# A change to a kernel

A Trainium2 kernel in raw Bass. Each change is traced through the code before it is run; then its result is given, and at the end why.

## The inputs

From the reference program:

~~~python
D_MODEL = 1024
BATCH = 1
SEQ = 512
DEPTH = 2
DEC_BATCH = 1
DEC_SEQ = 64
PAST_LEN = 1024
CHUNK = 64
N_MIXERS = 2
EXPAND = 2
D_INNER = EXPAND * D_MODEL
MEM_LEN = 256
MEM_HEADS = 4
MEM_HD = 128
MEM_W = MEM_HEADS * MEM_HD
SB_HEADS = 12
SB_HD = 128
SB_W = SB_HEADS * SB_HD
SB_BLOCK = 128
SWA_HEADS = 24
SWA_KV_HEADS = 3
SWA_GROUP = SWA_HEADS // SWA_KV_HEADS
SWA_HD = 64
SWA_W = SWA_HEADS * SWA_HD
SWA_KV_W = SWA_KV_HEADS * SWA_HD
WINDOW = 128
NUM_BUCKETS = 32
MAX_DISTANCE = 128
EPS = 1e-6
NEG_INF = -1e30
N_A = (DEPTH + 1) // 2
N_B = DEPTH // 2
IN_A = 3 * SB_W + MEM_W + D_INNER
IN_B = SWA_W + 2 * SWA_KV_W + MEM_W + D_INNER
kernel_name = 'hybrid_stickbreak_swa_stream_step'
_drawn_inputs = setup_inputs
def setup_inputs(seed: int = 0) -> dict:
    key = jax.random.key(seed)
    ks = jax.random.split(key, 20)
    f32 = jnp.float32
    nrm = lambda k, shp, s=1.0: (jax.random.normal(k, shp, f32) * s)
    return {
        'x_prompt': nrm(ks[0], (BATCH, SEQ, D_MODEL)),
        'x_sample': nrm(ks[1], (DEC_BATCH, DEC_SEQ, D_MODEL)),
        'mem_prompt': nrm(ks[2], (BATCH, MEM_LEN, D_MODEL)),
        'cache_sb_k': nrm(ks[3], (N_A, DEC_BATCH, PAST_LEN, SB_HEADS, SB_HD)),
        'cache_sb_v': nrm(ks[4], (N_A, DEC_BATCH, PAST_LEN, SB_HEADS, SB_HD)),
        'cache_swa_k': nrm(ks[5], (N_B, DEC_BATCH, WINDOW, SWA_KV_HEADS, SWA_HD)),
        'cache_swa_v': nrm(ks[6], (N_B, DEC_BATCH, WINDOW, SWA_KV_HEADS, SWA_HD)),
        'cache_mem_k': nrm(ks[7], (DEPTH, DEC_BATCH, MEM_LEN, MEM_HEADS, MEM_HD)),
        'cache_mem_v': nrm(ks[8], (DEPTH, DEC_BATCH, MEM_LEN, MEM_HEADS, MEM_HD)),
        'pre_norm': 1.0 + nrm(ks[9], (DEPTH, D_MODEL), 0.05),
        'post_norm': 1.0 + nrm(ks[10], (DEPTH, D_MODEL), 0.05),
        'mem_norm': 1.0 + nrm(ks[11], (DEPTH, D_MODEL), 0.05),
        'w_in_a': nrm(ks[12], (N_A, D_MODEL, IN_A), D_MODEL ** -0.5),
        'w_in_b': nrm(ks[13], (N_B, D_MODEL, IN_B), D_MODEL ** -0.5),
        'w_mem_kv': nrm(ks[14], (DEPTH, D_MODEL, 2 * MEM_W), D_MODEL ** -0.5),
        'w_out': nrm(ks[15], (DEPTH, D_INNER, D_MODEL), D_INNER ** -0.5),
        'rel_bias': nrm(ks[16], (NUM_BUCKETS, SWA_HEADS), 0.5),
        'sinks': nrm(ks[17], (N_B, SWA_HEADS), 0.5),
    }
def setup_inputs(seed=0):
    import zlib
    import numpy as np
    out = dict(_drawn_inputs(seed))
    spreads = {}
    factors = {'sinks': 8.0}
    for name, (base, spread) in spreads.items():
        noise = np.random.default_rng([zlib.crc32(name.encode()), seed]).standard_normal(out[name].shape)
        drawn = base * np.exp(spread * noise) if base else spread * noise
        out[name] = __import__('jax').numpy.asarray(drawn.astype(out[name].dtype))
    for name, factor in factors.items():
        out[name] = (out[name] * factor).astype(out[name].dtype)
    return out
~~~

## The kernel

This version passes the check below. Parts that the changes do not touch are left out, as marked.

~~~python
import math
from contextlib import ExitStack
import numpy as np
import concourse.bass as bass
from concourse import mybir
F32 = mybir.dt.float32
F32R = mybir.dt.float32r
ALU = mybir.AluOpType
ACT = mybir.ActivationFunctionType
AX = mybir.AxisListType
P = 128
D = 1024
KT = D // P
SEQ, DEC = 512, 64
SLOTS = 4
NT = SEQ // P
TOK = SEQ + DEC
HALF = TOK // 2
PAST = 1024
PT = PAST // P
SBH, SBD = 12, 128
MH, MD, MEM = 4, 128, 256
SWH, SWN, SWD = 24, 3, 64
WIN = 128
SWT = SWH * SWD // P
UT = 16
# ... lines 27 to 30 left out
W_MEM = [0, 0]
W_SB = 8
W_MIX_MEM = [W_SB + 4 * SBH, 0]
W_OUT = [W_MIX_MEM[0] + 2 * MH, 0]
W_MEM[1] = W_OUT[0] + 2 * KT
W_KV = W_MEM[1] + 8
W_SWA = W_KV + 3
W_MIX_MEM[1] = W_SWA + 2 * SWT
W_OUT[1] = W_MIX_MEM[1] + 2 * MH
# ... lines 40 to 42 left out
PAST_COL = 1024
NEW_COL = 1792
# ... lines 45 to 50 stand in the diff
def bucket_table():
# ... lines 52 to 60 left out
def build(nc, x_prompt, x_sample, mem_prompt, cache_sb_k, cache_sb_v, cache_swa_k, cache_swa_v, cache_mem_k,
# ... lines 62 to 65 left out
    with ctx:
        base = [(nc.sbuf_base + 31) // 32 * 32]
        def place(name, shape, at, dt=F32):
            return nc.alloc_sbuf_tensor_at(name, [P, *shape], dt, offset=at)
        def take(name, shape, dt=F32):
            at = base[0]
            base[0] += (4 * math.prod(shape) + 31) // 32 * 32
            return place(name, shape, at, dt)
# ... lines 74 to 79 stand in the diff
        ul_at = base[0]
        u_lo = take("u_lo", [UT, TOK], F32R)
        w_at = base[0]
        wst = take("w_stage", [SLOTS, KT, P])
        w_lo = place("w_lo", [SLOTS, KT, P], w_at, F32R)
        w_hi = take("w_hi", [SLOTS, KT, P], F32R)
# ... lines 86 to 91 left out
        g_pre, g_post, g_mem = [gains[:, c, :, :] for c in range(3)]
# ... lines 93 to 96 left out
        yT = place("yT", [KT, TOK], h_at)
        x_in = place("x_in", [NT + 1, D], u_at)
        y_tok = place("y_tok", [NT + 1, D], u_at)
        mkT = take("mem_kT", [MH, MEM])
        mvtok = take("mem_v_tok", [2, MH * MD])
        norm_at = base[0]
        sq = take("square", [2, TOK])
        acc = take("square_sum", [TOK])
        rs = take("rstd", [TOK])
        tmp = take("norm_tmp", [2, TOK])
        norm_end = max(base[0], norm_at + 8 * SB_COLS)
        rest = norm_end
        def overlay(names, at):
            out = []
            for name, shape, dt in names:
                out.append(place(name, shape, at, dt))
                at += 4 * math.prod(shape)
            assert at <= nc.sbuf_top
# ... lines 115 to 121 stand in the diff
             ("sb_past_kT", [PT, P], F32), ("sb_e", [SB_COLS], F32), ("silu", [TOK], F32)], rest)
        tail = 12 * TOK * 4
# ... lines 124 to 127 left out
        mq, prob, pT, mzs, bias = overlay(
# ... lines 129 to 138 left out
        ps = ctx.enter_context(nc.psum_tensor("ps", [P, 8, 512], F32))
# ... lines 140 to 147 left out
        w_hi_done, w_lo_done, proj_done = sem("w_hi_done"), sem("w_lo_done"), sem("proj_done")
        mem_in, mem_sum, mem_ln, mem_rstd, mem_scaled = [sem(n) for n in (
            "mem_in", "mem_sum", "mem_ln", "mem_rstd", "mem_scaled")]
        mem_t, mh_hi_done, mh_lo_done, memkv_sb, memtok_t, memtok_sb, mem_stored = [sem(n) for n in (
            "mem_t", "mh_hi_done", "mh_lo_done", "memkv_sb", "memtok_t", "memtok_sb", "mem_stored")]
        x_loaded, x_t, x_act, x_dve = sem("x_loaded"), sem("x_t"), sem("x_act"), sem("x_dve")
        sq_done, sq_sum, ssum, rs_ln, rstd = [sem(n) for n in ("sq_done", "sq_sum", "ssum", "rs_ln", "rstd")]
        h_f32, h_hi_done, h_lo_done, y_norm, x_new = [sem(n) for n in (
            "h_f32", "h_hi_done", "h_lo_done", "y_norm", "x_new")]
        tile_sb, pad_zero, k4_sb = sem("tile_sb"), sem("pad_zero"), sem("k4_sb")
        z_ready, abs_done, exp1_done, ln_done, sp_done, sp_masked, sp_hi_done, sp_lo_done = [sem(n) for n in (
            "z_ready", "abs_done", "exp1_done", "ln_done", "sp_done", "sp_masked", "sp_hi_done", "sp_lo_done")]
        carry_step, carry_hi_done, carry_lo_done, arg_ready, a_done, a_masked, o_ready = [sem(n) for n in (
            "carry_step", "carry_hi_done", "carry_lo_done", "arg_ready", "a_done", "a_masked", "o_ready")]
        t4_ready, t5_ready, t4_free, t5_free = sem("t4_ready"), sem("t5_ready"), sem("t4_free"), sem("t5_free")
        kc_in, vc_in, k_stored, v_stored = sem("kc_in"), sem("vc_in"), sem("k_stored"), sem("v_stored")
        tanh_done, silu_done, u_mul, u_hi_done, u_lo_done = [sem(n) for n in (
            "tanh_done", "silu_done", "u_mul", "u_hi_done", "u_lo_done")]
# ... lines 166 to 168 left out
        pt_ready, pt_sb, att_o = sem("pt_ready"), sem("pt_sb"), sem("att_o")
        mc_in, mv_in, mc_t, mc_sb, aq_sb = sem("mc_in"), sem("mv_in"), sem("mc_t"), sem("mc_sb"), sem("aq_sb")
        y_sb, y_t, y_t_sb, y_stored = sem("y_sb"), sem("y_t"), sem("y_t_sb"), sem("y_stored")
# ... lines 172 to 179 left out
        SB_W = SBH * SBD
        Z_A = 3 * SB_W + MH * MD
# ... lines 182 to 184 left out
        def _(sp):
            def load_w(w, turn, src, row, col):
                if w >= SLOTS:
                    sp.wait_ge(proj_done, 2 * (w - SLOTS + 1) + 2 * SLOTS * turn)
                sp.dma_start(wst[:, w % SLOTS, :, :], wtile(src, row, col)).then_inc(w_loaded[w % SLOTS], 16)
# ... lines 190 to 240 left out
            sp.dma_start(bias_full[:, 0:64, 192:256].rearrange("h q k -> q h k"),
                         negs[64:128, :].rearrange("q (h k) -> q h k", h=SWH)).then_inc(bm_out, 16)
            sp.dma_start(bias_full[:, 64:128, 0:64].rearrange("h q k -> q h k"),
                         negs[64:128, :].rearrange("q (h k) -> q h k", h=SWH)).then_inc(bm_out, 16)
# ... lines 245 to 259 stand in the diff
                    mv_in, 16)
# ... lines 261 to 300 left out
        def _(pool):
# ... lines 302 to 321 left out
            def split_lo(w, turn=0):
                pool.wait_ge(w_hi_done, w + 1 + SLOTS * turn)
                if w:
                    pool.wait_ge(w_lo_done, w + SLOTS * turn)
                else:
                    pool.wait_ge(neg_set, 1)
# ... lines 328 to 338 stand in the diff
                    pool.dma_start(op[0, 0].rearrange("(t p) h d -> p t h d", p=P)[:, :, h, :],
# ... lines 340 to 368 left out
            with pool.Fori(1, SBH - 1) as g:
                head(g)
# ... lines 371 to 389 stand in the diff
            pool.wait_ge(kvt_sb, 5)
            for n, (op, os_, cache) in enumerate(((o_swa_kp, o_swa_ks, cache_swa_k), (o_swa_vp, o_swa_vs, cache_swa_v))):
# ... lines 392 to 397 left out
            with pool.Fori(0, SWT // 2 - 1) as ip:
                for n in range(4):
                    split_lo(W_SWA + 3 + n, ip)
# ... lines 401 to 407 stand in the diff
        @block.tensor
        def _(pe):
            def mm(out, lhs, rhs, start, stop=True):
                return nc.tensor.matmul(out, lhs, rhs, start=start, stop=stop, skip_group_check=True)
            def three(out, lhs, rhs, start):
# ... lines 413 to 419 stand in the diff
                    for fs, fv in free:
                        pe.wait_ge(fs, fv)
# ... lines 422 to 429 stand in the diff
                return nc.tensor.transpose(out, in_, ident[0:rows, 0:rows])
# ... lines 431 to 447 stand in the diff
                        pe.wait_ge(memkv_sb, 8 * l + m - 1)
                    elif l:
                        pe.wait_ge(y_sb, 16)
# ... lines 451 to 458 stand in the diff
                        for m in range(MH):
                            last = transpose(ps[:, 2 + 2 * c + t, m * P:(m + 1) * P], src[:, m, t * P:(t + 1) * P])
                        last.then_inc(memtok_t, 1)
# ... lines 462 to 472 left out
            for t in range(NT + 1):
                n = P if t < NT else DEC
                for c in range(2):
                    if t == 0:
                        pe.wait_ge(bv_sb, 1)
                    if t:
                        pe.wait_ge((x_act, x_dve)[c], t)
# ... lines 480 to 489 stand in the diff
                pe.wait_ge(t5_free, 2 * g + 1)
                if not is_first(g):
                    pe.wait_ge(u_mul, 2 * g - 1)
# ... lines 493 to 558 left out
            def after(s, n):
                return [(half, [(s, n + half)]) for half in range(2)]
# ... lines 561 to 583 left out
            with pe.Fori(1, SBH - 1) as g:
                head(g)
# ... lines 586 to 591 stand in the diff
                pe.wait_ge(p_ready, 5 * j + 5)
                if not is_first(j):
                    pe.wait_ge(pt_sb, 3 * j)
# ... lines 595 to 600 left out
                bank, c0, n = (4, 0, DEC) if window else (2, 256, P)
                transpose(ps[0:n, bank, c0:c0 + DEC], prob[0:DEC, buf, NT, P:P + n], DEC)
                transpose(ps[:, bank, c0 + DEC:c0 + 2 * DEC], prob[0:DEC, buf, NT, 0:P], DEC).then_inc(pt_ready, 1)
            def mem_mixer(l):
                J = [0, MH + SWH][l]
                w = W_MIX_MEM[l]
                f0 = UT * l + 12
                def scores(m):
                    j = J + m
# ... lines 610 to 618 stand in the diff
                           t % 2 == 0).then_inc(s_ready, 1)
                def values(m):
                    j = J + m
                    pe.wait_ge(pt_sb, 3 * j + 3)
# ... lines 623 to 628 left out
                    for c in range(2):
                        last = mm(ps[:, 2, 448:512], mvs[:, c, m * MD:(m + 1) * MD],
# ... lines 631 to 641 stand in the diff
                            last = transpose(ps[:, 3 + c, m * MEM + t * P:m * MEM + (t + 1) * P],
# ... lines 643 to 646 left out
                for m in range(MH):
# ... lines 648 to 671 stand in the diff
            project(W_KV + 2, 0, after(kv_sb, 3))
# ... lines 673 to 752 left out
        def _(act):
            def split_hi(w, turn=0):
                s = w % SLOTS
                act.wait_ge(w_loaded[s], 16 * (w // SLOTS + 1) + 16 * turn)
                nc.scalar.activation(w_hi[:, s, :, :], wst[:, s, :, :], ACT.Copy).then_inc(w_hi_done, 1)
            def mem_norm_rows(l):
                act.wait_ge(mem_in, 16 * (l + 1))
                for t in range(2):
                    if l or t:
                        act.wait_ge(mem_sum, 2 * l + t)
                    nc.scalar.activation(mvT[:, :, :].rearrange("p m n -> p (m n)"), mt[:, t, :], ACT.Square,
                                         accum_out=mstat[:, t:t + 1]).then_inc(mem_sum, 1)
                act.wait_ge(mem_sum, 2 * l + 2)
                nc.scalar.activation(mstat[:, 0:2], mstat[:, 0:2], ACT.Ln, bias=eps[:, :], scale=1.0 / D).then_inc(
                    mem_ln, 1)
                act.wait_ge(mem_ln, l + 1)
# ... lines 769 to 782 stand in the diff
                    act.wait_ge(ssum, 2 * n + half + 1)
                    nc.scalar.activation(rs[:, cols], ps[:, half, 0:HALF], ACT.Ln, bias=eps[:, :],
                                         scale=1.0 / D).then_inc(rs_ln, 1)
                for half in range(2):
# ... lines 787 to 803 stand in the diff
                    if not is_first(f):
                        act.wait_ge(u_lo_done, f)
                    nc.scalar.activation(zbuf[:, half * HALF:(half + 1) * HALF], ps[:, 6 + half, 0:HALF], ACT.Tanh,
                                         scale=0.5).then_inc(tanh_done, 1)
# ... lines 808 to 814 left out
            for t in range(NT + 1):
                n = P if t < NT else DEC
                act.wait_ge(x_t, 2 * t + 1)
                nc.scalar.activation(xT[:, 0:4, t * P:t * P + n],
                                     ps[:, 0, :].rearrange("p (k n) -> p k n", k=4)[:, :, 0:n],
# ... lines 820 to 829 stand in the diff
                    if not is_first(g):
# ... lines 831 to 838 left out
            def sb_weights(g):
                for grp, (c0, c1) in enumerate(SB_GROUP):
                    act.wait_ge(arg_ready, 2 * g + grp + 1)
                    nc.scalar.activation(e[:, c0:c1], flat[:, c0:c1], ACT.Exp).then_inc(a_done, 1)
            def past_keys(h):
                for c, (bank, s, free) in enumerate(((5, t5_ready, t5_free), (4, t4_ready, t4_free))):
# ... lines 845 to 852 stand in the diff
                w = W_SB + 3
# ... lines 854 to 879 left out
            def probs_out(j, window):
                act.wait_ge(pt_ready, 3 * j + 1)
                nc.scalar.activation(pT[:, 0:SEQ], ps[:, 3, :], ACT.Copy).then_inc(pt_sb, 1)
                if window:
                    act.wait_ge(pt_ready, 3 * j + 3)
                    nc.scalar.activation(pT[:, SEQ + DEC:2 * SEQ], ps[:, 4, DEC:512], ACT.Copy).then_inc(pt_sb, 1)
                    nc.scalar.activation(pT[0:DEC, SEQ:SEQ + DEC], ps[0:DEC, 4, 0:DEC], ACT.Copy).then_inc(pt_sb, 1)
                else:
                    act.wait_ge(pt_ready, 3 * j + 2)
                    nc.scalar.activation(pT[:, SEQ:2 * SEQ], ps[:, 4, :], ACT.Copy).then_inc(pt_sb, 1)
                    act.wait_ge(pt_ready, 3 * j + 3)
                    nc.scalar.activation(pT[:, 2 * SEQ:2 * SEQ + 2 * DEC], ps[:, 2, 256:256 + 2 * DEC],
                                         ACT.Copy).then_inc(pt_sb, 1)
# ... lines 893 to 910 left out
            def out_tiles(l):
                for m in range(KT):
                    for c in range(2):
                        w = W_OUT[l] + 2 * m + c
                        if w + 2 < W_END:
                            split_hi(w + 2)
                    act.wait_ge(y_sb, 16 * l + 2 * m + 2)
# ... lines 918 to 931 stand in the diff
            for n, (r, c) in enumerate(((0, 0), (64, 0), (0, 1))):
                for a in range(2):
                    nc.scalar.activation(kdup[a * 64:a * 64 + 64, n, SEQ:SEQ + P],
                                         ps[r:r + 64, 5, c * P:(c + 1) * P], ACT.Copy).then_inc(kc_dup, 1)
            def swa_tile(ip, b, last=False):
# ... lines 937 to 939 left out
                for a in range(2):
                    exps(j + a, a, False, True)
                    act.wait_ge(neg_max, j + a + 1)
                    nc.scalar.activation(stat[:, a, 3, 0:5], stat[:, a, 1, 0:5], ACT.Exp,
# ... lines 944 to 952 stand in the diff
            split_hi(W_SWA + 2)
            act.wait_ge(mem_stored, 2 * 32)
# ... lines 955 to 963 left out
        def _(dve):
            V = nc.vector
            def mem_norm_rows(l):
                dve.wait_ge(mem_rstd, l + 1)
                for t in range(2):
                    V.tensor_scalar(mt[:, t, :], mt[:, t, :], mstat[:, 2 + t:3 + t], None, ALU.mult).then_inc(
# ... lines 970 to 977 stand in the diff
                    for t in range(2):
                        dve.wait_ge(memtok_t, 4 * l + 2 * c + t + 1)
                        V.tensor_copy(dst[:, t, :], ps[:, 2 + 2 * c + t, :]).then_inc(memtok_sb, 1)
            def add_squares(n):
                for k in range(KT):
                    dve.wait_ge(sq_done, KT * n + k + 1)
                    if k == 0:
                        if n:
                            dve.wait_ge(ssum, 2 * n)
                        V.tensor_copy(acc[:, :], sq[:, 0, :]).then_inc(sq_sum, 1)
                    else:
                        dve.wait_ge(sq_sum, KT * n + k)
                        V.tensor_tensor(acc[:, :], acc[:, :], sq[:, k % 2, :], ALU.add).then_inc(sq_sum, 1)
            def pre_scale(l):
                dve.wait_ge(rstd, 4 * l + 2)
                def lower(k):
                    dve.wait_ge(h_hi_done, KT * l + k + 1)
                    V.tensor_tensor(h_lo[:, k, :], tmp[:, k % 2, :], h_hi[:, k, :].bitcast(F32),
                                    ALU.subtract).then_inc(h_lo_done, 1)
                for k in range(KT):
                    if k >= 2:
                        dve.wait_ge(h_lo_done, KT * l + k - 1)
                    V.scalar_tensor_tensor(out=tmp[:, k % 2, :], in0=xT[:, k, :], scalar=g_pre[:, l, k:k + 1],
                                           in1=rs[:, :], op0=ALU.mult, op1=ALU.mult).then_inc(h_f32, 1)
                    if k:
                        lower(k - 1)
                lower(KT - 1)
            def post_scale(l):
                dve.wait_ge(rstd, 4 * l + 4)
                for k in range(KT):
                    if k >= 2:
                        dve.wait_ge(x_new, KT * l + k - 1)
                    V.scalar_tensor_tensor(out=tmp[:, k % 2, :], in0=yT[:, k, :], scalar=g_post[:, l, k:k + 1],
                                           in1=rs[:, :], op0=ALU.mult, op1=ALU.mult).then_inc(y_norm, 1)
            dve.wait_ge(ident_done, 5)
            V.tensor_copy(suffix[:, :], tmp[:, 0, P:2 * P]).then_inc(const_r, 1)
            V.tensor_copy(minus[:, :], tmp[:, 0, 0:P]).then_inc(const_r, 1)
            V.memset(eps[:, :], EPS).then_inc(const_r, 1)
            dve.wait_ge(gain_t, 1)
            V.tensor_copy(gains[:, :, :, :].rearrange("p c l k -> p (c l k)"), ps[:, 0, 0:48]).then_inc(const_r, 1)
# ... lines 1018 to 1038 stand in the diff
                dve.wait_ge(ln_done, 2 * g + grp + 1)
                V.scalar_tensor_tensor(out=e[:, c0:c1], in0=flat[:, c0:c1], scalar=0.0, in1=e[:, c0:c1], op0=ALU.max,
                                       op1=ALU.add).then_inc(sp_done, 1)
# ... lines 1042 to 1072 left out
            def new_values(h):
                dve.wait_ge(t5_ready, 2 * h + 2)
                if not is_first(h):
                    dve.wait_ge(v_stored, 32 * h)
                V.tensor_copy(vtok[:, 0:NT, :].rearrange("p t n -> p (t n)"), ps[:, 5, :]).then_inc(t5_free, 1)
# ... lines 1078 to 1085 stand in the diff
                                           op0=ALU.add, op1=ALU.mult).then_inc(silu_done, 1)
            def gate(f, at, o_sem, o_n, o_prompt, o_sample, zbuf):
                dve.wait_ge(silu_done, 2 * f + 2)
                for n, (o, cols) in enumerate(((o_prompt, slice(0, SEQ)), (o_sample, slice(SEQ, TOK)))):
                    dve.wait_ge(o_sem, o_n - 1 + n)
                    V.scalar_tensor_tensor(out=zbuf[:, cols], in0=o, scalar=0.5, in1=zbuf[:, cols], op0=ALU.mult,
                                           op1=ALU.mult).then_inc(u_mul, 1)
                dve.wait_ge(u_hi_done, f + 1)
                if is_first(f):
# ... lines 1095 to 1104 stand in the diff
            evac(w + 1, 0, kT)
# ... lines 1106 to 1128 left out
            g = SBH - 1
# ... lines 1130 to 1138 stand in the diff
                if window:
# ... lines 1140 to 1147 left out
                for t in range(NT + 1):
                    n = P if t < NT else DEC
                    c0, c1 = (P if window and t == 0 else 0), (192 if window and t == NT else MEM)
                    V.tensor_scalar(prob[0:n, buf, t, c0:c1], prob[0:n, buf, t, c0:c1], stat[0:n, buf, 4, t:t + 1],
                                    None, ALU.mult).then_inc(p_ready, 1)
            def mem_mixer(l):
# ... lines 1154 to 1160 stand in the diff
                    dve.wait_ge(s_ready, 5 * j + NT)
# ... lines 1162 to 1176 left out
            def out_tiles(l):
                n = 2 * l + 1
                for m in range(KT):
# ... lines 1180 to 1197 stand in the diff
            V_KV = W_KV
            for c in range(3):
                for half in range(2):
                    cols = slice(half * HALF, (half + 1) * HALF)
                    dve.wait_ge(proj_done, 2 * (V_KV + c) + half + 1)
                    bank = ps[:, 6 + half, 0:HALF]
                    for n, (r, tile) in enumerate(((0, 0), (64, 0), (0, 1))):
                        if tile == c:
                            for a in range(2):
                                end = min(cols.stop, SEQ)
                                dst = kdup[a * 64:a * 64 + 64, n, cols.start:end]
# ... lines 1209 to 1219 left out
            def biased(i, j, a):
# ... lines 1221 to 1235 left out
                V.tensor_scalar(stat[:, a, 1, 0:5], stat[:, a, 0, 0:5], sink[:, bass.ds(2 * i + a, 1)], -1.0,
                                ALU.max, ALU.mult).then_inc(neg_max, 1)
            def swa_tile(ip, b, last=False):
                w, j, f = W_SWA + 1 + 2 * b, 4 * ip + (MH + 2 * b), 2 * ip + (UT + b)
# ... lines 1240 to 1247 stand in the diff
                gate(f, i, att_o, 4 * i + (2 * MH + 4), ps[:, 5, :], ps[:, 2, 448:512], mzs)
# ... lines 1249 to 1252 left out
            swa_tile(SWT // 2 - 1, 0)
            swa_tile(SWT // 2 - 1, 1, True)
            mem_mixer(1)
            out_tiles(1)
            post_scale(1)
            for t in range(NT + 1):
                n = P if t < NT else DEC
                for c in range(2):
                    dve.wait_ge(y_t, 2 * t + c + 1)
# ... lines 1262 to 1280 left out
~~~

## The check

Each version is built for the chip and then run in the instruction-level simulator with its race detector on. The run must end, and the outputs must be finite and agree with the reference within bounds. A version can fail by a data race, a semaphore race, a deadlock, NaN or inf, wrong values, a read of memory that it has not written, or a refusal by the build. The simulator fills memory that was never written with NaN and refuses most reads of bytes that still belong to an earlier tile.

## Change 1, to the kernel above

~~~diff
--- before.py
+++ after.py
@@ -45,6 +45,8 @@
 SB_COLS = NEW_COL + DEC
 SB_GROUP = [(0, 1024), (1024, SB_COLS)]
 DIAG = [[(0, P), (512, P), (896, P)], [(1536, P), (NEW_COL, DEC)]]
+OUT_BANK = [6, 2]
+MEM_BANK = [[2, 3, 4, 5], [0, 1, 4, 5]]
 REL = 384
 def is_first(g):
     return isinstance(g, int) and g == 0
@@ -74,6 +76,7 @@
         xT = take("xT", [KT, TOK])
         h_at = base[0]
         h_hi = take("h_hi", [KT, TOK], F32R)
+        hl_at = base[0]
         h_lo = take("h_lo", [KT, TOK], F32R)
         u_at = base[0]
         u_hi = take("u_hi", [UT, TOK], F32R)
@@ -115,7 +118,8 @@
             return out
         mt, mvT, mktok = overlay(
             [("mem_tok", [2, D], F32), ("mem_vT", [MH, MEM], F32), ("mem_k_tok", [2, MH * MD], F32)], rest)
-        mh_hi, mh_lo = overlay([("mh_hi", [KT, MEM], F32R), ("mh_lo", [KT, MEM], F32R)], ul_at + 10240)
+        mh = [overlay([(f"mh_hi{l}", [KT, MEM], F32R), (f"mh_lo{l}", [KT, MEM], F32R)], at)
+              for l, at in enumerate((ul_at + 10240, hl_at))]
         sp_hi, sp_lo = overlay([("sp_hi", [SB_COLS], F32R), ("sp_lo", [SB_COLS], F32R)], norm_at)
         qT, kT, vT, vtok, kcT, e, zs = overlay(
             [("sb_qT", [TOK], F32), ("sb_kT", [5 * P], F32), ("sb_vT", [5 * P], F32), ("sb_v_tok", [5, P], F32),
@@ -245,15 +249,17 @@
             with sp.Fori(1, SBH - 2) as g:
                 load_head(g)
             load_head(SBH - 2, True)
+            w = W_MIX_MEM[0]
+            load_w(w, 0, w_in_a[0], 0, 3 * SB_W)
+            load_w(w + 1, 0, w_in_a[0], 0, Z_A + 12 * P)
             sp.wait_ge(o_ready, 2 * (SBH - 1))
             sp.dma_start(vc[:, :, :], past_v[:, :, SBH - 1, :]).then_inc(vc_in, 16)
             def load_mem_mixer(l, wi, q0, z0):
                 w = W_MIX_MEM[l]
-                load_w(w, 0, wi, 0, q0)
-                load_w(w + 1, 0, wi, 0, z0 + 12 * P)
-                sp.wait_ge(u_lo_done, UT * l + 12)
-                sp.wait_ge(v_stored, 32 * SBH)
-                sp.wait_ge(k_stored, 32 * SBH)
+                if l:
+                    load_w(w, 0, wi, 0, q0)
+                    load_w(w + 1, 0, wi, 0, z0 + 12 * P)
+                sp.wait_ge((arg_ready, h_lo_done)[l], (2 * SBH, 2 * KT)[l])
                 sp.dma_start(mks[:, :, :], cache_mem_k[l, 0].rearrange("(t p) h d -> p t (h d)", p=P)).then_inc(
                     mc_in, 16)
                 sp.dma_start(mvs[:, :, :], cache_mem_v[l, 0].rearrange("(t p) h d -> p t (h d)", p=P)).then_inc(
@@ -328,11 +334,9 @@
                 s = w % SLOTS
                 nc.gpsimd.tensor_tensor(w_lo[:, s, :, :], wst[:, s, :, :], w_hi[:, s, :, :].bitcast(F32),
                                         ALU.subtract).then_inc(w_lo_done, 1)
-            for m in range(W_SB + 1):
+            for m in range(W_SB + 3):
                 split_lo(m)
             store_mem(0)
-            split_lo(W_SB + 1)
-            split_lo(W_SB + 2)
             def store_heads(h):
                 pool.wait_ge(t4_free, 3 * h + 3)
                 for tok, op, os_, s in ((ktok, o_sb_kp, o_sb_ks, k_stored), (vtok, o_sb_vp, o_sb_vs, v_stored)):
@@ -371,19 +375,17 @@
             pool.wait_ge(w_lo_done, W_SB + 4 * SBH + 1)
             carries(SBH - 1)
             pool.wait_ge(carry_step, PT * SBH)
-            for w in range(W_SB + 4 * SBH + 1, W_OUT[0] + 2 * KT):
+            for w in range(W_SB + 4 * SBH + 1, W_MEM[1] + 2):
                 split_lo(w)
-            def add_residual(l):
-                for k in range(KT):
-                    pool.wait_ge(y_norm, KT * l + k + 1)
-                    if k:
-                        pool.wait_ge(x_new, KT * l + k)
-                    nc.gpsimd.tensor_tensor(xT[:, k, :], xT[:, k, :], tmp[:, k % 2, :], ALU.add).then_inc(x_new, 1)
-            pool.wait_ge(w_lo_done, W_MEM[1])
-            add_residual(0)
-            pool.wait_ge(x_new, KT)
-            for m in range(W_MEM[1], W_KV):
-                split_lo(m)
+            def add_residual(l, k):
+                pool.wait_ge(y_norm, KT * l + k + 1)
+                nc.gpsimd.tensor_tensor(xT[:, k, :], xT[:, k, :], tmp[:, k % 2, :], ALU.add).then_inc(x_new, 1)
+            for k in range(KT):
+                if k < 6:
+                    split_lo(W_MEM[1] + 2 + k)
+                pool.wait_ge(w_lo_done, W_MEM[1] + min(3 + k, 8))
+                add_residual(0, k)
+                pool.wait_ge(x_new, k + 1)
             store_mem(1)
             for w in range(W_KV, W_SWA + 3):
                 split_lo(w)
@@ -401,7 +403,10 @@
             for w in range(W_SWA + 3 + 2 * (SWT - 2), W_END):
                 split_lo(w)
             pool.wait_ge(w_lo_done, W_END)
-            add_residual(1)
+            for k in range(KT):
+                if k:
+                    pool.wait_ge(x_new, KT + k)
+                add_residual(1, k)
             pool.wait_ge(y_t_sb, 10)
             pool.dma_start(y_prompt[0].rearrange("(t p) d -> p t d", p=P), y_tok[:, 0:NT, :]).then_inc(y_stored, 16)
             pool.dma_start(y_sample[0], y_tok[0:DEC, NT, :]).then_inc(y_stored, 16)
@@ -413,7 +418,7 @@
                 mm(out, lhs[0], rhs[0], start)
                 mm(out, lhs[0], rhs[1], False)
                 return mm(out, lhs[1], rhs[0], False)
-            def project(w, turn, halves, src=(h_hi, h_lo), k0=0, first=True, ready=None, n=HALF):
+            def project(w, turn, halves, src=(h_hi, h_lo), k0=0, first=True, ready=None, bank=6):
                 s = w % SLOTS
                 for half, free in halves:
                     pe.wait_ge(w_lo_done, w + 1 + SLOTS * turn)
@@ -422,8 +427,8 @@
                     for k in range(KT):
                         if ready is not None and half == 0:
                             pe.wait_ge(ready[0], ready[1] + k + 1)
-                        at = slice(half * HALF, half * HALF + n)
-                        last = three(ps[:, 6 + half, 0:n], (w_hi[:, s, k, :], w_lo[:, s, k, :]),
+                        at = slice(half * HALF, half * HALF + HALF)
+                        last = three(ps[:, bank + half, 0:HALF], (w_hi[:, s, k, :], w_lo[:, s, k, :]),
                                      (src[0][:, k0 + k, at], src[1][:, k0 + k, at]), first and k == 0)
                     last.then_inc(proj_done, 1)
             def transpose(out, in_, rows=P):
@@ -431,17 +436,15 @@
             def mem_keys(l):
                 pe.wait_ge(mem_scaled, 2 * (l + 1))
                 for j in range(4):
-                    if l:
-                        pe.wait_ge(u_mul, 2 * UT)
                     for c in range(2):
                         for t in range(2):
                             k = 2 * j + c
-                            last = transpose(ps[:, 2 + j, c * MEM + t * P:c * MEM + t * P + P],
+                            last = transpose(ps[:, MEM_BANK[l][j], c * MEM + t * P:c * MEM + t * P + P],
                                              mt[:, t, k * P:(k + 1) * P])
                     last.then_inc(mem_t, 1)
-            def mem_project(l):
+            def mem_project(l, first, end):
                 pe.wait_ge(mh_lo_done, KT * (l + 1))
-                for m in range(8):
+                for m in range(first, end):
                     w = W_MEM[l] + m
                     pe.wait_ge(w_lo_done, w + 1)
                     if m >= 2:
@@ -451,8 +454,9 @@
                     for c in range(2):
                         for k in range(4 * c, 4 * c + 4):
                             last = three(ps[:, 6 + m % 2, 0:MEM], (w_hi[:, w % SLOTS, k, :], w_lo[:, w % SLOTS, k, :]),
-                                         (mh_hi[:, k, :], mh_lo[:, k, :]), k == 0)
+                                         (mh[l][0][:, k, :], mh[l][1][:, k, :]), k == 0)
                         last.then_inc(proj_done, 1)
+            def mem_token_major(l):
                 pe.wait_ge(memkv_sb, 8 * (l + 1))
                 for c, src in ((0, mkT), (1, mvT)):
                     for t in range(2):
@@ -480,10 +484,10 @@
                     for k in range(4):
                         last = transpose(ps[:, c, k * P:k * P + n], x_in[0:n, t, (4 * c + k) * P:(4 * c + k + 1) * P], n)
                     last.then_inc(x_t, 1)
-            mem_project(0)
-            pe.wait_ge(x_act, 5)
-            pe.wait_ge(x_dve, 5)
+            mem_project(0, 0, 3)
             sum_squares(0)
+            mem_project(0, 3, 8)
+            mem_token_major(0)
             def sb_scores(g):
                 pe.wait_ge(tile_sb, 6 * g + 4)
                 pe.wait_ge(t4_free, 3 * g + 2)
@@ -586,6 +590,7 @@
             g = SBH - 1
             sb_scores(g)
             project(W_SB + 4 * SBH - 1, 0, z_used(g, 6 * g + 5))
+            project(W_MIX_MEM[0], 0, [(0, [(t4_free, 3 * SBH)]), (1, [(t5_free, 2 * SBH)])], bank=4)
             sb_suffix(g)
             sb_values(g)
             def turn_probs(j, buf, window):
@@ -610,9 +615,11 @@
                     pe.wait_ge(aq_sb, 2 * j + 2 if l == 0 else 2 * MH + 2 * SWT + 2 * m + 2)
                     if j:
                         pe.wait_ge(exp_done, 5 * j)
-                    if m or l:
-                        pe.wait_ge(u_mul, 2 * (f0 + m))
+                    if m == 0:
+                        pe.wait_ge(u_mul, 2 * f0 - 1)
                     for t in range(NT + 1):
+                        if t == NT:
+                            pe.wait_ge(u_mul, 2 * (f0 + m))
                         n = P if t < NT else DEC
                         keys = mkT if t < NT else mksT
                         mm(ps[0:n, t // 2, (t % 2) * MEM:(t % 2) * MEM + MEM], mq[:, t * P:t * P + n], keys[:, m, :],
@@ -631,11 +638,13 @@
                                   pT[:, 2 * SEQ + (1 - c) * DEC:2 * SEQ + (2 - c) * DEC], c == 0)
                     last.then_inc(att_o, 1)
                 nq = 0 if l == 0 else 2 * MH + 2 * SWT
-                project(w, 0, after(silu_done, 2 * f0 - 1))
+                if l:
+                    project(w, 0, after(silu_done, 2 * f0 - 1))
                 pe.wait_ge(mc_in, 16 * (l + 1))
-                pe.wait_ge(u_mul, 2 * f0)
-                pe.wait_ge(t4_free, 3 * SBH)
-                pe.wait_ge(t5_free, 2 * SBH)
+                if l:
+                    pe.wait_ge(pt_sb, 3 * (MH + SWH))
+                else:
+                    pe.wait_ge(aq_sb, 2)
                 for c in range(2):
                     for m in range(2):
                         for t in range(2):
@@ -648,24 +657,25 @@
                     scores(m)
                     project(w + 2 * m + 1, 0, after(aq_sb, nq + 2 * m + 1))
                     turn_probs(J + m, m % 2, False)
-                    nxt = after(silu_done, 2 * (f0 + m) + 1)
                     if m < MH - 1:
-                        project(w + 2 * m + 2, 0, nxt[0:1])
+                        project(w + 2 * m + 2, 0, after(silu_done, 2 * (f0 + m) + 1))
                     values(m)
-                    if m < MH - 1:
-                        project(w + 2 * m + 2, 0, nxt[1:2])
             def out_project(l):
                 pe.wait_ge(u_lo_done, UT * (l + 1))
                 for m in range(KT):
                     for c in range(2):
                         w = W_OUT[l] + 2 * m + c
-                        free = [] if c else ([(y_sb, 16 * l + 2 * m)] if m else [(silu_done, 2 * UT * (l + 1))])
-                        project(w, 0, [(0, free), (1, free)], src=(u_hi, u_lo), k0=KT * c, first=c == 0)
+                        free = [] if c else ([(y_sb, 16 * l + 2 * m - 2)] if m > 1 else [(silu_done, 2 * UT * (l + 1))])
+                        project(w, 0, [(0, free), (1, free)], src=(u_hi, u_lo), k0=KT * c, first=c == 0,
+                                bank=OUT_BANK[m % 2])
+                    if l == 0 and m == 5:
+                        mem_keys(1)
             mem_mixer(0)
             out_project(0)
+            mem_project(1, 0, 2)
             sum_squares(1)
-            mem_keys(1)
-            mem_project(1)
+            mem_project(1, 2, 8)
+            mem_token_major(1)
             sum_squares(2)
             project(W_KV, 0, [(0, [(memkv_sb, 16)]), (1, [(memkv_sb, 16)])], ready=(h_lo_done, KT))
             project(W_KV + 1, 0, after(kv_sb, 1))
@@ -769,14 +779,13 @@
                 nc.scalar.activation(mstat[:, 2:4], mstat[:, 0:2], ACT.Exp, scale=-0.5).then_inc(mem_rstd, 1)
                 for k in range(KT):
                     act.wait_ge(mem_t, 4 * l + k // 2 + 1)
-                    nc.scalar.activation(mh_hi[:, k, :], ps[:, 2 + k // 2, (k % 2) * MEM:(k % 2 + 1) * MEM], ACT.Copy,
+                    nc.scalar.activation(mh[l][0][:, k, :], ps[:, MEM_BANK[l][k // 2], (k % 2) * MEM:(k % 2 + 1) * MEM], ACT.Copy,
                                          scale=g_mem[:, l, k:k + 1]).then_inc(mh_hi_done, 1)
-            def mem_tiles(l):
-                for m in range(8):
-                    split_hi(W_MEM[l] + m + 2)
-                    act.wait_ge(proj_done, 2 * (W_MEM[l] + m) + 2)
-                    dst = mkT[:, m, :] if m < MH else mvT[:, m - MH, :]
-                    nc.scalar.activation(dst, ps[:, 6 + m % 2, 0:MEM], ACT.Copy).then_inc(memkv_sb, 1)
+            def mem_tile(l, m, ahead):
+                act.wait_ge(proj_done, 2 * (W_MEM[l] + m) + 2)
+                dst = mkT[:, m, :] if m < MH else mvT[:, m - MH, :]
+                nc.scalar.activation(dst, ps[:, 6 + m % 2, 0:MEM], ACT.Copy).then_inc(memkv_sb, 1)
+                split_hi(W_MEM[l] + m + ahead)
             def rstd_rows(n):
                 for half in range(2):
                     cols = slice(half * HALF, (half + 1) * HALF)
@@ -787,17 +796,15 @@
                     cols = slice(half * HALF, (half + 1) * HALF)
                     act.wait_ge(rs_ln, 2 * n + half + 1)
                     nc.scalar.activation(rs[:, cols], rs[:, cols], ACT.Exp, scale=-0.5).then_inc(rstd, 1)
-            def square_x(n, l):
-                for k in range(KT):
-                    if l:
-                        act.wait_ge(x_new, k + 1)
-                    if k >= 2 or n:
-                        act.wait_ge(sq_sum, KT * n + k - 1)
-                    nc.scalar.activation(sq[:, k % 2, :], xT[:, k, :], ACT.Square).then_inc(sq_done, 1)
-            def norm_hi(l):
-                for k in range(KT):
-                    act.wait_ge(h_f32, KT * l + k + 1)
-                    nc.scalar.activation(h_hi[:, k, :], tmp[:, k % 2, :], ACT.Copy).then_inc(h_hi_done, 1)
+            def square_x(n, l, k):
+                if l:
+                    act.wait_ge(x_new, k + 1)
+                if k >= 2 or n:
+                    act.wait_ge(sq_sum, KT * n + k - 1)
+                nc.scalar.activation(sq[:, k % 2, :], xT[:, k, :], ACT.Square).then_inc(sq_done, 1)
+            def norm_hi(l, k):
+                act.wait_ge(h_f32, KT * l + k + 1)
+                nc.scalar.activation(h_hi[:, k, :], tmp[:, k % 2, :], ACT.Copy).then_inc(h_hi_done, 1)
             def tanh_z(f, w, turn, zbuf):
                 for half in range(2):
                     act.wait_ge(proj_done, 2 * w + half + 1 + 2 * SLOTS * turn)
@@ -820,10 +827,17 @@
                                      ACT.Copy).then_inc(x_act, 1)
             act.wait_ge(x_act, 5)
             act.wait_ge(x_dve, 5)
-            square_x(0, 0)
-            mem_tiles(0)
+            for k in range(KT):
+                square_x(0, 0, k)
+                if k in (2, 5):
+                    split_hi(2 + k // 3)
+            for m in range(3):
+                mem_tile(0, m, 4)
             rstd_rows(0)
-            norm_hi(0)
+            for k in range(KT):
+                norm_hi(0, k)
+                if k + 3 < 8:
+                    mem_tile(0, k + 3, 4)
             def softplus(g):
                 for grp, (c0, c1) in enumerate(SB_GROUP):
                     act.wait_ge(z_ready, 2 * g + grp + 1)
@@ -845,8 +859,7 @@
                     act.wait_ge(s, (2 * h + 1) if c == 0 else (3 * h + 2))
                     nc.scalar.activation(kcT[:, 4 * c:4 * c + 4, :].rearrange("p j n -> p (j n)"), ps[:, bank, :],
                                          ACT.Copy).then_inc(free, 1)
-            split_hi(W_SB + 2)
-            split_hi(W_SB + 3)
+            act.wait_ge(mem_stored, 32)
             past_keys(0)
             split_hi(W_SB + 4)
             def head(g):
@@ -918,14 +931,20 @@
                     n = 2 * l + 1
                     act.wait_ge(sq_sum, KT * n + m - 1)
                     nc.scalar.activation(sq[:, m % 2, :], yT[:, m, :], ACT.Square).then_inc(sq_done, 1)
+                    if l == 0 and m == 4:
+                        mem_norm_rows(1)
             mem_mixer(0)
             out_tiles(0)
+            mem_tile(1, 0, 2)
+            mem_tile(1, 1, 2)
             rstd_rows(1)
-            mem_norm_rows(1)
-            square_x(2, 1)
-            mem_tiles(1)
+            for k in range(KT):
+                if k < 6:
+                    mem_tile(1, k + 2, 2)
+                square_x(2, 1, k)
             rstd_rows(2)
-            norm_hi(1)
+            for k in range(KT):
+                norm_hi(1, k)
             split_hi(W_KV + 2)
             split_hi(W_SWA)
             act.wait_ge(kvt_ready, 6)
@@ -944,9 +963,9 @@
                                          bias=sink[:, bass.ds(2 * i + a, 1)]).then_inc(sink_exp, 1)
                     if a == 0:
                         tanh_z(f, w, ip, mzs)
+                        probs_out(j, True)
                 if not last:
                     split_hi(w + 3, ip)
-                probs_out(j, True)
                 probs_out(j + 1, True)
                 u_round(f, i, mzs)
             split_hi(W_SWA + 1)
@@ -970,8 +989,8 @@
                         mem_scaled, 1)
                 for k in range(KT):
                     dve.wait_ge(mh_hi_done, KT * l + (k | 1) + 1)
-                    V.scalar_tensor_tensor(out=mh_lo[:, k, :], in0=ps[:, 2 + k // 2, (k % 2) * MEM:(k % 2 + 1) * MEM],
-                                           scalar=g_mem[:, l, k:k + 1], in1=mh_hi[:, k, :].bitcast(F32), op0=ALU.mult,
+                    V.scalar_tensor_tensor(out=mh[l][1][:, k, :], in0=ps[:, MEM_BANK[l][k // 2], (k % 2) * MEM:(k % 2 + 1) * MEM],
+                                           scalar=g_mem[:, l, k:k + 1], in1=mh[l][0][:, k, :].bitcast(F32), op0=ALU.mult,
                                            op1=ALU.subtract).then_inc(mh_lo_done, 1)
             def mem_tiles(l):
                 for c, dst in enumerate((mktok, mvtok)):
@@ -1018,21 +1037,23 @@
             dve.wait_ge(bv_ready, 1)
             V.tensor_copy(negs[0:SWH, 0:REL], ps[0:SWH, 1, 0:REL]).then_inc(bv_sb, 1)
             mem_norm_rows(0)
+            V.memset(kT[:, TOK:5 * P], 0.0).then_inc(pad_zero, 1)
+            V.memset(vT[:, TOK:5 * P], 0.0).then_inc(pad_zero, 1)
             for t in range(NT + 1):
                 n = P if t < NT else DEC
                 dve.wait_ge(x_t, 2 * t + 2)
                 V.tensor_copy(xT[:, 4:8, t * P:t * P + n],
                               ps[:, 1, :].rearrange("p (k n) -> p k n", k=4)[:, :, 0:n]).then_inc(x_dve, 1)
             add_squares(0)
+            pre_scale(0)
             mem_tiles(0)
-            pre_scale(0)
-            def evac(w, turn, dst, scale=None, s=tile_sb, halves=(0, 1)):
+            def evac(w, turn, dst, scale=None, s=tile_sb, halves=(0, 1), bank=6):
                 for half in halves:
                     dve.wait_ge(proj_done, 2 * w + half + 1 + 2 * SLOTS * turn)
                     if scale is None:
-                        V.tensor_copy(dst[:, half * HALF:(half + 1) * HALF], ps[:, 6 + half, 0:HALF]).then_inc(s, 1)
+                        V.tensor_copy(dst[:, half * HALF:(half + 1) * HALF], ps[:, bank + half, 0:HALF]).then_inc(s, 1)
                     else:
-                        V.tensor_scalar(dst[:, half * HALF:(half + 1) * HALF], ps[:, 6 + half, 0:HALF], scale, None,
+                        V.tensor_scalar(dst[:, half * HALF:(half + 1) * HALF], ps[:, bank + half, 0:HALF], scale, None,
                                         ALU.mult).then_inc(s, 1)
             def softplus(g, grp):
                 c0, c1 = SB_GROUP[grp]
@@ -1078,8 +1099,8 @@
                 dve.wait_ge(t4_ready, 3 * h + 3)
                 V.tensor_copy(ktok[:, NT, :], ps[:, 4, 0:P]).then_inc(k4_sb, 1)
                 V.tensor_copy(vtok[:, NT, :], ps[:, 4, P:2 * P]).then_inc(t4_free, 1)
-            def silu(f, zbuf):
-                for half in range(2):
+            def silu(f, zbuf, halves=(0, 1)):
+                for half in halves:
                     cols = slice(half * HALF, (half + 1) * HALF)
                     dve.wait_ge(tanh_done, 2 * f + half + 1)
                     V.scalar_tensor_tensor(out=zbuf[:, cols], in0=zbuf[:, cols], scalar=1.0, in1=ps[:, 6 + half, 0:HALF],
@@ -1095,10 +1116,7 @@
                     dve.wait_ge(bm_out, 32)
                 V.tensor_tensor(u_lo[:, at, :], zbuf[:, :], u_hi[:, at, :].bitcast(F32), ALU.subtract).then_inc(
                     u_lo_done, 1)
-            dve.wait_ge(mem_stored, 32)
             dve.wait_ge(earlier_done, 2)
-            V.memset(kT[:, TOK:5 * P], 0.0).then_inc(pad_zero, 1)
-            V.memset(vT[:, TOK:5 * P], 0.0).then_inc(pad_zero, 1)
             SCALE = SBD ** -0.5
             w = W_SB
             evac(w, 0, qT, SCALE)
@@ -1130,9 +1148,10 @@
             softplus(g, 0)
             softplus(g, 1)
             mask_softplus(g)
-            silu(g, zs)
             split_softplus(g)
             split_carry(g)
+            silu(g, zs)
+            evac(W_MIX_MEM[0], 0, mq, MD ** -0.5, aq_sb, bank=4)
             mask_weights(g)
             gate(g, g, o_ready, 2 * g + 2, ps[:, 0, :], ps[:, 2, 0:DEC], zs)
             def normalise(j, buf, window):
@@ -1154,7 +1173,8 @@
                 J = [0, MH + SWH][l]
                 w = W_MIX_MEM[l]
                 nq = 0 if l == 0 else 2 * MH + 2 * SWT
-                evac(w, 0, mq, MD ** -0.5, aq_sb)
+                if l:
+                    evac(w, 0, mq, MD ** -0.5, aq_sb)
                 for m in range(MH):
                     j, f = J + m, UT * l + 12 + m
                     buf = m % 2
@@ -1180,18 +1200,19 @@
                     w = W_OUT[l] + 2 * m + 1
                     for half in range(2):
                         dve.wait_ge(proj_done, 2 * w + half + 1)
-                        V.tensor_copy(yT[:, m, half * HALF:(half + 1) * HALF], ps[:, 6 + half, 0:HALF]).then_inc(
-                            y_sb, 1)
+                        V.tensor_copy(yT[:, m, half * HALF:(half + 1) * HALF],
+                                      ps[:, OUT_BANK[m % 2] + half, 0:HALF]).then_inc(y_sb, 1)
                     dve.wait_ge(sq_done, KT * n + m + 1)
                     if m == 0:
                         V.tensor_copy(acc[:, :], sq[:, 0, :]).then_inc(sq_sum, 1)
                     else:
                         dve.wait_ge(sq_sum, KT * n + m)
                         V.tensor_tensor(acc[:, :], acc[:, :], sq[:, m % 2, :], ALU.add).then_inc(sq_sum, 1)
+                    if l == 0 and m == 4:
+                        mem_norm_rows(1)
             mem_mixer(0)
             out_tiles(0)
             post_scale(0)
-            mem_norm_rows(1)
             add_squares(2)
             mem_tiles(1)
             pre_scale(1)
@@ -1240,8 +1261,9 @@
                 i = 2 * ip + b
                 biased(i, j, 0)
                 normalise(j, 0, True)
+                silu(f, mzs, (0,))
                 biased(i, j, 1)
-                silu(f, mzs)
+                silu(f, mzs, (1,))
                 normalise(j + 1, 1, True)
                 if not last:
                     evac(w + 1, ip, mq, SWD ** -0.5, aq_sb)
~~~

### Trace

1. Hunks, in order.
 - `OUT_BANK` and `MEM_BANK` are new bank tables. `mh` becomes two pairs, layer 1 at `hl_at`.
 - SP: tiles W_MIX_MEM[0] and +1 load earlier. The mks/mvs waits become arg_ready 24 or h_lo_done 16.
 - Pool: split_lo runs to W_SB+2 before store_mem(0). Later it runs to W_MEM[1]+1, then split and residual alternate per k.
 - PE: `project` takes a bank. mem_keys(1) sits inside out_project(0) and mem_project is cut into ranges. Mixer 0's query projection moves to banks 4 and 5. Score waits change.
 - ACT: mem_tile, square_x and norm_hi become per-k; mem_norm_rows(1) moves into out_tiles(0).
 - DVE: pad memsets, pre_scale(0), silu and the mq evacuation move; mem_norm_rows(1) moves into out_tiles(0); the swa silu splits by half.

2. Tile numbers. W_SB = 8 and W_MIX_MEM[0] = 8+48 = 56. W_OUT[0] = 56+8 = 64 and W_MEM[1] = 64+16 = 80. W_KV = 88.

3. Does mh[1] fit h_lo? h_lo is 8*576*4 = 18432 bytes per partition. Two [8,256] fp32 tiles take 16384. `yT` lies at `h_at` and is 18432 bytes, exactly h_hi, so it ends where h_lo begins. The rewrite of h_lo in pre_scale(1) follows mem_tiles(1) on DVE, which waits memtok_t. PE raises that after all of mem_project(1). The space and the reuse close there.

4. Query tile 56 in banks 4 and 5. It waits `(t4_free, 3 * SBH)` = 36 and `(t5_free, 2 * SBH)` = 24, the last releases of the transpose banks. proj_done runs 112 after tile 55 and 114 after tile 56, and evac waits 113 and 114. Could project(57) then overwrite z in banks 6 and 7 before silu reads it? scores(0) stands ahead of it on PE and waits u_mul 23 and 24, which gate(11) raises after silu_done 24. That closes it. The placement of mq, mks and mvs is in lines left out, so their new, earlier writes cannot be settled here.

5. Startup. ACT's mem_tile(0, m, 4) splits tiles 4, 5, 6 for m = 0, 1, 2; two splits in square_x cover tiles 2 and 3. mem_project(0, 0, 3) needs lo tiles 0 to 2, all reachable. Tiles 7 to 11 come from norm_hi's loop, k = 0 to 4. norm_hi k waits h_f32 from pre_scale, which needs only rstd and its own h_hi/h_lo steps. No wait returns to a later ACT step.

6. mem_keys(1) after m == 5 of out_project(0). It needs mem_scaled 4, so ACT and DVE must get into mem_norm_rows(1) in their m == 4 bodies. PE at m = 5 needs tiles 74 and 75. ACT's `split_hi(w + 2)` at m = 4 reaches tile 64+9+2 = 75, just enough. The free wait at m = 5 is y_sb 8, raised at m = 3. DVE at m = 4 needs sq_done for m = 4, issued before ACT's mem_norm_rows(1). Banks 0, 1, 4, 5 are disjoint from the output banks 6, 7, 2, 3. The SP position of the second memory load is left out, so mem_in 32 is not judged.

7. After out_tiles(0), ACT has split through tile 64+15+2 = 81. mem_project(1, 0, 2) uses tiles 80 and 81; for these the `elif l` branch waits `y_sb, 16`, freeing banks 6 and 7. mem_tile(1, 0, 2) then splits tile 82 and mem_tile(1, 1, 2) splits tile 83. rstd_rows(1) follows and releases post_scale(0).

8. Can the joint loops of ACT, Pool and DVE all advance? The lines are:
 - ACT, iteration k: `mem_tile(1, k + 2, 2)`, which splits tile 80+k+4, then `square_x(2, 1, k)`.
 - Pool, iteration k: `split_lo(W_MEM[1] + 2 + k)`, then add_residual(0, k), raising x_new to k+1.
 - DVE: post_scale(0) for k = 0 to 7, then add_squares(2).

9. Trips by hand.
 - Pool k = 0 and 1 split tiles 82 and 83, both available, and x_new reaches 2.
 - ACT k = 0: proj of tile 82 arrives once its lo half is done; tile 84's hi half is written. square_x waits x_new 1 and `sq_sum, KT * n + k - 1` = 15. add_squares(0) gave 8 and out_tiles(0) another 8, so sq_sum stands at 16. It passes.
 - ACT k = 1: tile 85's hi half, x_new 2, sq_sum 16. It passes.
 - ACT k = 2: mem_tile(1, 4, 2) writes tile 86's hi half. square_x then waits x_new 3, and sq_sum 16+2-1 = 17.

10. Who raises sq_sum to 17? The first step of add_squares(2), behind post_scale(0) on DVE's in-order stream. post_scale at k = 7 executes `dve.wait_ge(x_new, KT * l + k - 1)` with l = 0, that is x_new 6. Pool raises x_new to 6 in its iteration k = 5. Before that residual comes split_lo(80+2+5 = 87), whose first line is `pool.wait_ge(w_hi_done, w + 1 + SLOTS * turn)` = 88.

11. Is tile 87's hi half already made by ACT's k = 2? mem_tile(1, m, 2) splits tile 82+m, so tile 87 belongs to m = 5, ACT iteration k = 3. At k = 2 w_hi_done is 87, tiles 0 to 86. Pool gets through k = 4 with tile 86, so x_new stops at 5. DVE passes post_scale k = 6 with x_new 5 and stops at k = 7.

12. The cycle: ACT k = 2 waits sq_sum 17 from DVE; DVE waits x_new 6 from Pool; Pool waits w_hi_done 88 from ACT k = 3. No other printed line raises these semaphores in between. Before the change Pool ran add_residual(0) with no split between the residuals, so post_scale could finish while ACT stood in square_x.

13. The remaining places. In the swa tile, probs_out(j) moves ahead of split_hi and silu is halved; tanh_z still precedes both halves, and the pT waits keep their counts. add_residual(1, k) keeps the x_new wait at the caller for k > 0.

14. Weighing. The three-engine wait in step 12 depends on counts alone, so it holds on every schedule that reaches layer 0's residual. The unseen overlays of mq and mks could only bring an earlier failure, such as a race or a refused read, for which no printed line speaks. The forecast is a stop, with ACT, Pool and DVE waiting on each other and PE behind them.

Verdict before the run: it deadlocks (chance of passing: 3 in 100).

### Result

The version deadlocked.

~~~text
DeadlockException: Deadlock detected!
simulate(): machine quiescent with 9 timeline(s) still parked — deadlock:
  Core 0: PL waits for ACT, ACT waits for DVE, DVE waits for PL.
  The program has branches, so an instruction said to be still to come may never run.
  Core 0: PL is stuck at I-793 (EventSemaphore, just before kernel.py:335): w_hi_done (Sem109) is 87 and must be >= 88. ACT I-7425 (Activation, kernel.py:767) would add 1, but comes 2 instructions after I-7421, where ACT is stuck; 35 more instructions would add to it.
  Core 0: ACT is stuck at I-7421 (Activation, kernel.py:804): sq_sum (Sem129) is 16 and must be >= 17. DVE I-8466 (TensorCopy, kernel.py:1006) would add 1, but comes 2 instructions after I-8463, where DVE is stuck; 15 more instructions would add to it.
  Core 0: DVE is stuck at I-8463 (TensorScalarPtr, kernel.py:1029): x_new (Sem137) is 5 and must be >= 6. PL I-797 (TensorTensor, kernel.py:382) would add 1, but comes 3 instructions after I-793, where PL is stuck; 10 more instructions would add to it.
  Core 0: PE is stuck at I-3793 (EventSemaphore, just before kernel.py:416): w_lo_done (Sem110) is 87 and must be >= 88. PL I-794 (TensorTensor, kernel.py:335) would add 1, but comes 1 instruction after I-793, where PL is stuck; 35 more instructions would add to it.
  Core 0: SP is stuck at I-316 (DMACopy, ker
~~~

## Trying a fix

Steps 10 to 12 found this fault. Pool's missing `w_hi_done` 88 is tile 87's hi half; ACT's missing `sq_sum` 17 is the first `add_squares(2)` step; DVE's missing `x_new` 6 is `add_residual(0, 5)`. That residual must precede `split_lo` of tile 87.

~~~diff
--- before.py
+++ after.py
@@ -382,9 +382,9 @@
                 nc.gpsimd.tensor_tensor(xT[:, k, :], xT[:, k, :], tmp[:, k % 2, :], ALU.add).then_inc(x_new, 1)
             for k in range(KT):
+                pool.wait_ge(w_lo_done, W_MEM[1] + min(2 + k, 8))
+                add_residual(0, k)
+                pool.wait_ge(x_new, k + 1)
                 if k < 6:
                     split_lo(W_MEM[1] + 2 + k)
-                pool.wait_ge(w_lo_done, W_MEM[1] + min(3 + k, 8))
-                add_residual(0, k)
-                pool.wait_ge(x_new, k + 1)
             store_mem(1)
             for w in range(W_KV, W_SWA + 3):
~~~

Residual 5 now needs only lo tiles through 86, whose hi half ACT's k = 2 writes before its square. `x_new` 6 frees DVE, `sq_sum` reaches 17, and ACT k = 3 supplies tile 87. The `w_lo_done` counts become 82 to 88, matching the splits already issued. Residual 0 needs `rstd` 4, which needs tiles only through 83. The remaining risk is layer 1, hidden so far: the reordered `probs_out`, and memory loads whose overlays are left out. Chance of passing: 77 in 100.

The patched version passed the check.

The pass confirms that the `sq_sum`, `x_new`, `w_hi_done` cycle is gone; the patched version was not run on a chip. The patch cures it by order, keeping the alternation. Its price: tile 82's lo half, and PE's projection of that tile, now stand behind residual 0. "That residual must precede" is too strong: DVE could instead start `add_squares(2)` before `post_scale(0)` ends. The check asked for no other mending.

## Why change 1 failed

The rule comes from the code: each engine takes its own waits in order, and each awaited increment stands behind another wait of the cycle.

In the earlier kernel `add_residual(0)` ran whole on Pool, and `square_x(2, 1)` on ACT, with no memory tile between their steps.

A chip would stop too (not run): the counts do not depend on timing, and the Trainium skill's page "Debugging Trainium Hangs" lists unsatisfiable semaphore waits as a cause of hangs.

The trace in hindsight. Steps 8 to 12 decided it.

Steps 4 and 6 left the overlays of mq, mks and mvs and the SP position of the second memory load open. The patched version leaves those lines of change 1 as they were and passes, so the simulator accepts them; that settles nothing for a chip.

To carry over. When a change interleaves two loops on one engine, such as splits with residuals, run the matching loops of the other engines trip by trip and check that a loop left whole does not hold back an increment which the interleaved ones need part-way through.
